# A change to a kernel

A Trainium2 kernel in Tile. Each change is traced through the code before it is run; then its result is given, and at the end why.

## The inputs

From the reference program:

~~~python
D_MODEL = 1024
BATCH = 1
SEQ = 512
DEPTH = 2
MIX_WIDTH = D_MODEL
RWKV_WIDTH = MIX_WIDTH // 2
HEAD_SIZE = 64
RWKV_HEADS = RWKV_WIDTH // HEAD_SIZE
DECAY_LORA = 64
AAA_LORA = 64
MV_LORA = 32
GATE_LORA = 128
RWKV_COLS = 3 * RWKV_WIDTH + DECAY_LORA + AAA_LORA + GATE_LORA
POOL_WIDTH = MIX_WIDTH - RWKV_WIDTH
POOL_WINDOWS = (2, 4, 8, 16)
POOL_GROUP = POOL_WIDTH // len(POOL_WINDOWS)
IN_COLS = RWKV_COLS + POOL_WIDTH
GN_EPS = 64e-5
NORM_EPS = 1e-6
N_KEYS = 128
N_EXPERTS = N_KEYS * N_KEYS
PEER_HEADS = 8
PEER_QDIM = 256
PEER_HALF = PEER_QDIM // 2
PEER_TOPK = 16
TOK_BLOCK = 128
kernel_name = "hybrid_rwkv7_pool_peer_adaln"
~~~

The reference program's inputs, by name, type and shape:

~~~text
x: float32 [1, 512, 1024]
c: float32 [1, 1024]
ada_w: float32 [2, 1024, 6144]
ada_b: float32 [2, 6144]
ln1_g: float32 [2, 1024]
w_in: float32 [2, 1024, 2304]
mu_shift: float32 [2, 1792]
w0: float32 [2, 512]
w_up: float32 [2, 64, 512]
a0: float32 [2, 512]
a_up: float32 [2, 64, 512]
g_up: float32 [2, 128, 512]
vres_down: float32 [1, 1024, 32]
vres_mu: float32 [1, 32]
vres_v0: float32 [1, 512]
vres_up: float32 [1, 32, 512]
k_k: float32 [2, 512]
k_a: float32 [2, 512]
r_k: float32 [2, 8, 64]
lnx_g: float32 [2, 512]
lnx_b: float32 [2, 512]
pool_w: float32 [2, 4, 128, 128]
pool_scale: float32 [2, 512]
w_out: float32 [2, 1024, 1024]
ln2_g: float32 [2, 1024]
peer_q: float32 [2, 1024, 2048]
peer_keys: float32 [2, 8, 2, 128, 128]
peer_u: float32 [2, 16384, 1024]
peer_v: float32 [2, 16384, 1024]
lnf_g: float32 [1024]
~~~

## The kernel

This version passes the check below. Parts that the changes do not touch are left out, as marked.

~~~python
import math
from contextlib import ExitStack
import numpy as np
import concourse.bass as bass
import concourse.tile as tile
from concourse import mybir
F32 = mybir.dt.float32
F32R = mybir.dt.float32r
F16 = mybir.dt.float16
I32 = mybir.dt.int32
U32 = mybir.dt.uint32
AF = mybir.ActivationFunctionType
ALU = mybir.AluOpType
PSUM = bass.MemoryType.PSUM
DRAM = bass.MemoryType.DRAM
P = 128
T = 512
NT = T // P
D = 1024
ND = D // P
L = 2
CH = 32
NCH = T // CH
CDEC = math.exp(-0.5)
NK = 128
TOPK = 16
NH = 8
GT = 1
TD = T - GT * P
NTD = NT - GT
SPILL = 64
GPRE = 48
NS0 = 6
GSP = 0.5
NROW = 6
AHEAD = 1
NWSP = 3
WAHEAD = 3
GSC = 4096.0
LAG = 2
S2 = 40
TB = 8
GB = 32
IG = 4
NEG = -3.0e38
NB = [TOPK // (a + 1) for a in range(TOPK)]
OFF = [sum(NB[:a]) for a in range(TOPK)]
NC = sum(NB)
VEC = [("ln1", 8), ("ln2", 8), ("adab", 48), ("mu", 14), ("vmu", 1), ("a0", 4), ("v0", 4), ("kk", 4), ("ka", 4),
       ("rk", 4), ("lng", 4), ("lnb", 4), ("psc", 4)]
VOFF = {}
_o = 0
for _n, _w in VEC:
    VOFF[_n] = (_o, _w)
    _o += _w
NVEC = _o
CONSTS = [("ident", 128), ("le", 128), ("lt", 128), ("bones", 128), ("iota", 128), ("cnt", 4 * 16), ("bmean", 128),
          ("hsel", 2), ("hmean", 2), ("one", 1)]
COFF = {}
_o = 0
for _n, _w in CONSTS:
    COFF[_n] = (_o, _w)
    _o += _w
NCONST = _o
SM_WUP, SM_AUP, SM_GUP, SM_VUP, SM_POOL = 0, 512, 1024, 512, 1536
NSM = 2048
def const_array():
# ... lines 68 to 70 left out
    c = {
# ... lines 72 to 77 left out
        "hmean": ((s // 64) == np.arange(2)[None, :]) / 64.0,
        "iota": np.broadcast_to(r[None, :], (P, P)),
        "cnt": np.broadcast_to(np.concatenate([1.0 / np.minimum(np.arange(1, 17), w) for w in (2, 4, 8, 16)])[None, :], (P, 64)),
        "bmean": ((s // 64) == (t // 64)) / 64.0,
    }
    return np.concatenate([np.asarray(c[n], np.float32) for n, _ in CONSTS], axis=1)
def body(ctx, tc, A, tap=None):
    nc = tc.nc
    V, S, G, TE = nc.vector, nc.scalar, nc.gpsimd, nc.tensor
    tap = tap or (lambda *a: None)
    pers = ctx.enter_context(tc.tile_pool(name="pers", bufs=1))
    st = ctx.enter_context(tc.tile_pool(name="st", bufs=3))
    hh = ctx.enter_context(tc.tile_pool(name="hh", bufs=16))
    s2 = ctx.enter_context(tc.tile_pool(name="s2", bufs=S2))
    pss = ctx.enter_context(tc.tile_pool(name="pss", bufs=2, space=PSUM))
    dr = ctx.enter_context(tc.tile_pool(name="dr", bufs=1, space=DRAM))
    cnt = [0]
    def nm(p):
        cnt[0] += 1
        return f"{p}{cnt[0]}"
    psp = [None]
    def bank(shape=(P, T)):
        return psp[0].tile(list(shape), F32, tag="ps", name=nm("ps"))
    def sbank(shape=(P, T)):
        return pss.tile(list(shape), F32, tag="pss", name=nm("pss"))
    def s2t(name, shape=(P, T), dt=F32):
        return s2.tile(list(shape), dt, tag="s2", name=nm(name))
    def hht(name, shape=(P, T), dt=F32R):
        return hh.tile(list(shape), dt, tag="hh", name=nm(name))
    ct = pers.tile([P, ND], F32, name="ct")
    nc.sync.dma_start(ct, A["cT"])
    sc_ = pers.tile([P, ND], F32, name="silu_c")
    S.activation(sc_, ct, AF.Sigmoid)
    V.tensor_tensor(sc_, sc_, ct, op=ALU.mult)
    const = pers.tile([P, NCONST], F32, name="const")
    nc.sync.dma_start(const, A["const"])
    def C(n):
        o, w = COFF[n]
        return const[:, o:o + w]
    ident = C("ident")
    epsn = pers.tile([P, 1], F32, name="epsn")
    V.memset(epsn, 1e-6)
    epsg = pers.tile([P, 1], F32, name="epsg")
    V.memset(epsg, 64e-5)
    vecs = []
    for l in range(L):
        v = pers.tile([P, NVEC], F32, name=f"vec{l}")
        nc.sync.dma_start(v, A["vec"][l])
        vecs.append(v)
    lnf = pers.tile([P, ND], F32, name="lnf")
    nc.sync.dma_start(lnf, A["lnf"])
    x = []
    for k in range(ND):
        x.append(s2t("x"))
        nc.sync.dma_start(x[k], A["xT"][:, k])
    mods = [pers.tile([P, 48], F32, name=f"mod{l}") for l in range(L)]
    A1 = [pers.tile([P, ND], F32, name=f"A1_{l}") for l in range(L)]
    A2 = [pers.tile([P, ND], F32, name=f"A2_{l}") for l in range(L)]
    def ada_acc(l, g, side=False, early=False):
        acc = s2t("acc")
        for q in range(4):
            w = [s2t("ada") for _ in range(2)] if early else st.tile([P, 2, T], F32, tag="raw", name=nm("raw"))
            if early:
                for kk in range(2):
                    nc.sync.dma_start(w[kk], A["ada"][l, g, q, :, kk])
            else:
                nc.sync.dma_start(w, A["ada"][l, g, q])
                w = [w[:, 0], w[:, 1]]
            for kk in range(2):
                k = 2 * q + kk
                if side:
                    S.activation(acc if k == 0 else w[kk], w[kk], AF.Copy, scale=sc_[:, k:k + 1])
                    if k > 0:
                        G.tensor_tensor(acc, acc, w[kk], op=ALU.add)
                elif k == 0:
                    V.tensor_scalar(acc, w[kk], sc_[:, 0:1], None, op0=ALU.mult)
                else:
                    V.scalar_tensor_tensor(acc, w[kk], sc_[:, k:k + 1], acc, op0=ALU.mult, op1=ALU.add)
        return acc
    def ada_mod(l, g, acc):
        pt = sbank((P, 4))
        for m in range(4):
            TE.matmul(pt[:, m:m + 1], acc[:, m * P:(m + 1) * P], C("one"), start=True, stop=True)
        o = VOFF["adab"][0]
        V.tensor_tensor(mods[l][:, 4 * g:4 * g + 4], pt, vecs[l][:, o + 4 * g:o + 4 * g + 4], op=ALU.add)
    def zipped(*lists):
        lists = [z for z in lists if z]
        n = max(len(z) for z in lists)
        done = [0] * len(lists)
        for i in range(n):
            for j, z in enumerate(lists):
                while done[j] < len(z) * (i + 1) // n:
                    z[done[j]]()
                    done[j] += 1
    def vec(l, n, i=0, w=1):
        o = VOFF[n][0]
        return vecs[l][:, o + i:o + i + w]
    def mod_scale(l, which):
        a, ln, off = (A1, "ln1", 8) if which == 1 else (A2, "ln2", 32)
        V.scalar_tensor_tensor(a[l], mods[l][:, off:off + 8], 1.0, vec(l, ln, 0, 8), op0=ALU.add, op1=ALU.mult)
    seq = []
    for l in range(L):
        seq += [(f"w_in{l}", n) for n in [12, 4, 5, 6, 7, 0, 1, 2, 3, 13] + [18] * l + [8, 9, 10, 11, 14, 15, 16, 17]]
        seq += [("w_out", l, n) for n in range(ND)]
        seq += [("peer_q", l, n) for n in range(16)]
        seq += [("uT", l, n) for n in range(NK)]
    ready, taken = [], [0]
    def split_next():
        i = len(ready)
        if i == len(seq):
            return
        src = A[seq[i][0]]
        for n in seq[i][1:]:
            src = src[n]
        raw = st.tile([P, D], F32, tag="raw", name=nm("raw"))
        nc.sync.dma_start(raw, src)
        w = st.tile([P, 2, D], F32R, tag="wsp", name=nm("wsp"), bufs=NWSP)
        S.activation(w[:, 0], raw, AF.Copy)
        (V if i % 2 else G).tensor_tensor(w[:, 1], raw, w[:, 0].bitcast(F32), op=ALU.subtract)
        ready.append(w)
    def weights(*key):
        i = taken[0]
        assert seq[i] == key, (seq[i], key)
        taken[0] += 1
        while len(ready) < min(i + WAHEAD, len(seq)):
            split_next()
        w, ready[i] = ready[i], None
        return w
    def mm3(pt, w, hs, order=range(ND)):
        n = 0
        for k in order:
            hi, lo = hs[k]
            wh, wl = w[:, 0, k * P:(k + 1) * P], w[:, 1, k * P:(k + 1) * P]
            for a, b in ((wh, hi), (wh, lo), (wl, hi)):
                TE.matmul(pt, a, b, start=(n == 0), stop=(n == 3 * ND - 1))
                n += 1
    def spread(cols, w):
        pt = bank((P, NT, P))
        if w > 1:
            ex = s2t("ex", (P, NT * w, P // w))
            S.activation(ex, cols.unsqueeze(2).to_broadcast([P, NT * w, P // w]), AF.Copy)
            ex = ex.rearrange("p a b -> p (a b)")
        for t in range(NT):
            lhs = cols[:, t:t + 1].to_broadcast([P, P]) if w == 1 else ex[:, t * P:(t + 1) * P]
            TE.matmul(pt[:, t], lhs, ident, start=True, stop=True)
        return pt.rearrange("p a b -> p (a b)")
    def rms_rstd():
        pts = [bank((P, 1)) for _ in range(NT)]
        for k in range(ND):
            sq = s2t("sq")
            S.activation(sq, x[k], AF.Square)
            for t in range(NT):
                TE.matmul(pts[t], sq[:, t * P:(t + 1) * P], C("one"), start=(k == 0), stop=(k == ND - 1))
        rs = s2t("rs", (P, NT))
        for t in range(NT):
            S.activation(rs[:, t:t + 1], pts[t], AF.Sqrt, bias=epsn, scale=1.0 / D)
        V.reciprocal(rs, rs)
        return spread(rs, 1)
    def norm_mod(scale, shift):
        rstd = rms_rstd()
        hs = []
        for k in range(ND):
            t = s2t("nt")
            V.scalar_tensor_tensor(t, x[k], scale[:, k:k + 1], rstd, op0=ALU.mult, op1=ALU.mult)
            hi, lo = hht("hi"), hht("lo")
            S.activation(hi, t, AF.Identity, bias=shift[:, k:k + 1])
            V.scalar_tensor_tensor(lo, t, shift[:, k:k + 1], hi.bitcast(F32), op0=ALU.add, op1=ALU.subtract)
            hs.append((hi, lo))
        return hs
    for g in range(4):
        ada_mod(0, g, ada_acc(0, g, early=True))
    mod_scale(0, 1)
    vfirst = dr.tile([4, P, T], F32, name="vfirst")
    gd = dr.tile([TD // GB, P, NK, GB], F32, name="gscr")
    xs = dr.tile([ND, P, T], F32, name="xs")
    def mixer(l):
        with ExitStack() as mctx:
            m = mctx.enter_context(tc.tile_pool(name=f"mix{l}", bufs=1))
            psp[0] = mctx.enter_context(tc.tile_pool(name=f"psm{l}", bufs=5, space=PSUM))
            psc = mctx.enter_context(tc.tile_pool(name=f"psc{l}", bufs=1, space=PSUM))
            ascr = dr.tile([4, 4 * NH, CH, CH], F32, name=f"ascr{l}")
            fscr = dr.tile([4, 4 * NH, CH, CH], F32, name=f"fscr{l}")
            sm = m.tile([P, NSM], F32, name="sm")
            nc.sync.dma_start(sm, A["small"][l])
            omu = m.tile([P, 15], F32, name="omu")
            o = VOFF["mu"][0]
            V.tensor_scalar(omu, vecs[l][:, o:o + 15], -1.0, 1.0, op0=ALU.mult, op1=ALU.add)
            omka = m.tile([P, 4], F32, name="omka")
            V.tensor_scalar(omka, vec(l, "ka", 0, 4), -1.0, 1.0, op0=ALU.mult, op1=ALU.add)
            Fb = m.tile([P, NH, NT, P], F32, name="Fb")
            G.memset(Fb, 0.0)
            Fi = m.tile([P, CH, CH], F32, name="Fi")
            G.memset(Fi, 0.0)
            G.memset(Fi.rearrange("p a b -> p (a b)")[:, 0:CH * CH:CH + 1], 1.0)
            def keep(n):
                return [m.tile([P, T], F32, name=f"{n}{p}") for p in range(4)]
            rt_, bv_ = keep("rt"), keep("bv")
            at_, bt_, kt_, v_ = ([None] * 4 for _ in range(4))
            PC = m.tile([P, 4, NCH], F32, name="PC")
            hs = norm_mod(A1[l], mods[l][:, 0:8])
            tap(f"h{l}", hs)
            def project(n):
                w = weights(f"w_in{l}", n)
                pt = sbank()
                mm3(pt, w, hs)
                return pt
            def shifted(n, out):
                pt = project(n)
                mi = n if n < 14 else 14
                S.activation(out, pt, AF.Identity, scale=omu[:, mi:mi + 1])
                V.scalar_tensor_tensor(out[:, 1:], pt[:, :T - 1], vec(l, "mu", mi), out[:, 1:], op0=ALU.mult, op1=ALU.add)
                return out
            def c3(z):
                return z.rearrange("p (c t) -> p c t", t=CH)
            def n3(z):
                return z.rearrange("p (n t) -> p n t", n=NT)
# ... lines 294 to 298 left out
            for t in range(NT):
# ... lines 300 to 302 left out
                S.activation(sg, pt, AF.Sigmoid)
                sig.append(sg)
            for p in range(4):
                pt = bank()
# ... lines 307 to 312 left out
            for p in range(4):
                ch = slice(p * P, (p + 1) * P)
                sq = s2t("sq")
                at_[p], kt_[p] = s2t("at"), s2t("kt")
                G.tensor_scalar(at_[p], ks[p], vec(l, "kk", p), None, op0=ALU.mult)
                G.tensor_tensor(sq, at_[p], at_[p], op=ALU.mult)
# ... lines 319 to 326 left out
                V.tensor_copy(PC[:, p], c3(Pd)[:, :, CH - 1])
                Pds.append(Pd)
            nrm = s2t("nrm", (P, 4, NT * 2))
            S.activation(nrm, nst, AF.Sqrt)
# ... lines 331 to 333 left out
            for p in range(4):
                k, a, at, Pd, Pi = ks[p], bt_[p], at_[p], Pds[p], kt_[p]
                V.tensor_tensor(at, at, spread(nrm[:, p], 2), op=ALU.mult)
                ka = s2t("ka")
                V.tensor_scalar(ka, a, vec(l, "ka", p), omka[:, p:p + 1], op0=ALU.mult, op1=ALU.add)
                V.tensor_tensor(a, a, at, op=ALU.mult)
                V.tensor_tensor(a, a, Pi, op=ALU.mult)
                V.scalar_tensor_tensor(c3(at)[:, :, 1:], c3(at)[:, :, 1:], -1.0, c3(Pd)[:, :, :CH - 1], op0=ALU.mult, op1=ALU.mult)
                V.tensor_scalar(c3(at)[:, :, 0:1], c3(at)[:, :, 0:1], -1.0, None, op0=ALU.mult)
                G.tensor_tensor(k, ka, k, op=ALU.mult)
                G.tensor_tensor(Pi, k, Pi, op=ALU.mult)
                for h in range(2):
# ... lines 346 to 348 left out
                    for t in range(NT):
                        ts_ = slice(t * P, (t + 1) * P)
                        TE.matmul(pt[:, t], at[hr, ts_], a[hr, ts_], start=True, stop=True)
                    for cc in range(4):
                        rows = slice(cc * CH, (cc + 1) * CH)
                        if h == 0:
                            S.activation(acmp[hd // 4][rows, hd % 4], pt[rows, :, rows], AF.Copy)
                        else:
                            V.tensor_copy(acmp[hd // 4][rows, hd % 4], pt[rows, :, rows])
                if p % 2 == 1:
# ... lines 359 to 362 left out
            Ai = m.tile([P, CH, CH], F32, name="Ai")
            nc.sync.dma_start(Ai, ascr.rearrange("c i t s -> (c i) t s"))
            HB = CH // 2
            pr = m.tile([P, 4, HB, HB], F32, name="prod")
# ... lines 367 to 369 left out
            def solve_row(t):
                for b in range(2):
                    o = b * HB
                    prt = pr.rearrange("p a b c -> p (a b c)")[:, b * t * t:(b + 1) * t * t].rearrange("p (a b) -> p a b", a=t)
                    V.tensor_tensor(prt, Fi[:, o:o + t, o:o + t], Ai[:, o + t:o + t + 1, o:o + t].to_broadcast([P, t, t]), op=ALU.mult)
                    V.tensor_reduce(Fi[:, o:o + t, o + t], prt, axis=mybir.AxisListType.X, op=ALU.add)
            def solve_off(q, dst, lhs, rhs):
                V.tensor_tensor(pr, lhs[:, q:q + 4].unsqueeze(2).to_broadcast([P, 4, HB, HB]), rhs.unsqueeze(1).to_broadcast([P, 4, HB, HB]), op=ALU.mult)
                V.tensor_reduce(dst[:, q:q + 4], pr, axis=mybir.AxisListType.X, op=ALU.add)
            def solve_out():
                nc.sync.dma_start(fscr.rearrange("c i t s -> (c i) t s"), Fi)
                for cc in range(4):
                    rows = slice(cc * CH, (cc + 1) * CH)
                    nc.sync.dma_start(Fb[rows, :, :, rows].rearrange("c h n t -> c (h n) t"), fscr[cc].rearrange("i c t -> c i t"))
            solve = [lambda t=t: solve_row(t) for t in range(1, HB)]
            for dst, lhs, rhs in ((zz, Fi[:, 0:HB, 0:HB], Ai[:, HB:, 0:HB]), (Fi[:, 0:HB, HB:], zz, Fi[:, HB:, HB:].rearrange("p u t -> p t u"))):
                solve += [lambda q=q, a=(dst, lhs, rhs): solve_off(q, *a) for q in range(0, HB, 4)]
            solve.append(solve_out)
            def r_tile(p):
                r = shifted(p, bv_[p])
                V.tensor_tensor(rt_[p], r, Pds[p], op=ALU.mult)
                V.scalar_tensor_tensor(r, r, vec(l, "rk", p), kps[p], op0=ALU.mult, op1=ALU.mult)
            def g_tile():
                shifted(13, gdt)
                S.activation(gdt, gdt, AF.Sigmoid)
            def lam_tile():
                vdt = shifted(18, s2t("vdt"))
                for p in range(4):
                    pt = bank()
                    TE.matmul(pt, sm[0:32, SM_VUP + p * P:SM_VUP + (p + 1) * P], vdt[0:32], start=True, stop=True)
                    lams.append(s2t("lam"))
                    S.activation(lams[p], pt, AF.Sigmoid, bias=vec(l, "v0", p))
            def v_tile(p):
                v = v_[p] = shifted(8 + p, s2t("v"))
                if l == 0:
                    nc.sync.dma_start(vfirst[p], v)
                else:
                    vf, lam = s2t("vf"), lams[p]
                    nc.sync.dma_start(vf, vfirst[p])
                    G.tensor_tensor(vf, vf, v, op=ALU.subtract)
                    G.tensor_tensor(vf, vf, lam, op=ALU.mult)
                    V.tensor_tensor(v, v, vf, op=ALU.add)
                pt = bank()
                TE.matmul(pt, C("bones"), bv_[p], start=True, stop=True)
                V.tensor_tensor(bv_[p], v, pt, op=ALU.mult)
            def pool_tile(g):
# ... lines 416 to 420 left out
                for i in range(g + 1):
                    s = 1 << i
                    acc = s2t("win")
                    S.activation(acc[:, 0:s], src[:, 0:s], AF.Copy)
                    G.tensor_tensor(acc[:, s:], src[:, s:], src[:, :T - s], op=ALU.add)
                    src = acc
                G.tensor_tensor(src[:, :w], src[:, :w], C("cnt")[:, g * 16:g * 16 + w], op=ALU.mult)
                G.tensor_tensor(src[:, :w], src[:, :w], d[:, :w], op=ALU.subtract)
                V.scalar_tensor_tensor(d[:, w:], src[:, w:], 1.0 / w, d[:, w:], op0=ALU.mult, op1=ALU.subtract)
                S.activation(d[:, :w], src[:, :w], AF.Copy)
                pin.append(d)
            lst = [lambda p=p: r_tile(p) for p in range(4)] + [g_tile] + ([lam_tile] if l > 0 else [])
            lst += [lambda p=p: v_tile(p) for p in range(4)]
            zipped(lst, solve)
            for g in range(4):
                pool_tile(g)
            ys = [None] * 8
            def pool_out(g):
                pt = psp[0].tile([P, T], F32, tag="ps", name=nm("ps"))
                TE.matmul(pt, sm[:, SM_POOL + g * P:SM_POOL + (g + 1) * P], pin[g], start=True, stop=True)
                hi, lo = hht("phi"), hht("plo")
                S.activation(hi, pt, AF.Copy, scale=vec(l, "psc", g))
                V.scalar_tensor_tensor(lo, pt, vec(l, "psc", g), hi.bitcast(F32), op0=ALU.mult, op1=ALU.subtract)
                ys[4 + g] = (hi, lo)
            nb = [0]
            def bank2(shape=(P, T)):
                nb[0] += 1
                return sbank(shape) if nb[0] % 4 == 0 else psp[0].tile(list(shape), F32, tag="ps", name=nm("ps"))
            def pair(p):
# ... lines 450 to 453 left out
                def scaled(n, src):
                    def f():
                        b = s2t(n)
                        V.tensor_tensor(c3(b), c3(src), PC[:, p].unsqueeze(2).to_broadcast([P, NCH, CH]), op=ALU.mult)
                        z[n] = b
                    return f
                def transposed(n, src, outs=None):
                    def f():
                        s_ = z[src] if isinstance(src, str) else src
                        pt = bank2((P, NT, P))
                        for t in range(NT):
                            TE.transpose(pt[:, t], s_[:, t * P:(t + 1) * P], ident)
                        if n == "AX":
                            for h in range(2):
                                z["AX", h] = q3("AX")
                                S.activation(z["AX", h][:, :, 0:64], pt[:, :, hrs[h]], AF.Copy)
                        else:
                            z[n] = q3(n)
                            S.activation(z[n], pt, AF.Copy)
                    return f
                def gram(n, h, lh, rh, mk):
                    def f():
                        pt = bank2((P, NT, P))
                        for t in range(NT):
                            ts_ = slice(t * P, (t + 1) * P)
                            TE.matmul(pt[:, t], lh[hrs[h], ts_], rh[hrs[h], ts_], start=True, stop=True)
                        z[n, h] = hht(n, (P, NT, P), F32)
                        V.tensor_tensor(z[n, h], pt, C(mk).unsqueeze(1).to_broadcast([P, NT, P]), op=ALU.mult)
                    return f
                def xm(h):
                    def f():
                        px = bank2((P, NT, 64))
                        for t in range(NT):
                            TE.matmul(px[:, t], z["ak", h][:, t], z["vT"][:, t, hrs[h]], start=True, stop=True)
                        S.activation(z["AX", h][:, :, 64:128], px, AF.Copy)
                    return f
                def wu(h):
                    def f():
                        if h == 0:
                            z["W"], z["U"] = q3("W"), q3("U")
                        pw = bank2((P, NT, P))
                        for t in range(NT):
                            TE.matmul(pw[:, t], Fb[:, 2 * p + h, t], z["AX", h][:, t], start=True, stop=True)
                        S.activation(z["W"][:, :, hrs[h]], pw[:, :, 0:64], AF.Copy)
                        S.activation(z["U"][:, :, hrs[h]], pw[:, :, 64:128], AF.Copy)
                    return f
                def rhat():
                    pr = bank2((P, NT, P))
                    for h in range(2):
                        for t in range(NT):
                            TE.matmul(pr[hrs[h], t], z["W"][:, t, hrs[h]], z["rb", h][:, t], start=True, stop=True)
                    V.tensor_tensor(n3(rt), pr, n3(rt), op=ALU.add)
                def gmat(cc):
                    def f():
                        rows = slice(cc * CH, (cc + 1) * CH)
                        pg = bank2((P, NT, P))
                        for t in range(NT):
                            TE.matmul(pg[:, t], z["W"][rows, t], z["bT"][rows, t], start=True, stop=True, tile_position=(cc * CH, 0))
                        z["G", cc] = q3("G")
                        V.tensor_tensor(z["G", cc], pg, C("bones").unsqueeze(1).to_broadcast([P, NT, P]), op=ALU.mult)
                    return f
                def hmat(cc):
                    def f():
                        rows = slice(cc * CH, (cc + 1) * CH)
                        ph = bank2((P, NT, 64))
                        for t in range(NT):
                            for h in range(2):
                                hr = hrs[h]
                                TE.matmul(ph[hr, t], z["bT"][rows, t, hr], z["U"][rows, t, hr], start=True, stop=False, tile_position=(cc * CH, h * 64))
                                TE.matmul(ph[hr, t], z["kT"][rows, t, hr], z["vT"][rows, t, hr], start=False, stop=True, tile_position=(cc * CH, h * 64))
                        if cc % 2 == 0:
                            z["H", cc // 2] = s2t("H", (P, 2, NT, 64))
                        S.activation(z["H", cc // 2][:, cc % 2], ph, AF.Copy)
                    return f
                def ypart():
                    py = bank2((P, NT, P))
                    for h in range(2):
                        for t in range(NT):
                            TE.matmul(py[hrs[h], t], z["U"][:, t, hrs[h]], z["rb", h][:, t], start=True, stop=False)
                            TE.matmul(py[hrs[h], t], z["vT"][:, t, hrs[h]], z["rkm", h][:, t], start=False, stop=True)
                    z["y"] = s2t("y")
                    S.activation(n3(z["y"]), py, AF.Copy)
                blocks = [scaled("bb", bt), scaled("kb", kt), transposed("vT", v), gram("ak", 0, kt, at, "lt"), gram("ak", 1, kt, at, "lt"),
                          transposed("AX", at), transposed("bT", "bb"), transposed("kT", "kb"), xm(0), xm(1),
                          gram("rb", 0, bt, rt, "le"), gram("rb", 1, bt, rt, "le"), wu(0), wu(1),
                          gram("rkm", 0, kt, rt, "le"), gram("rkm", 1, kt, rt, "le"),
                          gmat(0), hmat(0), gmat(1), hmat(1), gmat(2), hmat(2), gmat(3), hmat(3), rhat, ypart]
                def chain(c):
                    def f():
                        if c == 0:
                            z["M"] = [s2t("M", (P, 8, 64)) for _ in range(2)]
                            S.activation(z["M"][0][:, 1], z["H", 0][:, 0, 0], AF.Copy)
                            return
                        M = lambda i: z["M"][i // 8][:, i % 8]
                        hc = z["H", (c % 4) // 2][:, c % 2, c // 4]
                        pm = psc.tile([P, 64], F32, tag="psc", name=nm("psc"))
                        TE.matmul(pm, z["G", c % 4][:, c // 4], M(c), start=True, stop=True)
                        V.scalar_tensor_tensor(hc, M(c), PC[:, p, c:c + 1], hc, op0=ALU.mult, op1=ALU.add)
                        V.tensor_tensor(M(c + 1), hc, pm, op=ALU.add)
                    return f
                def yout():
                    y = z["y"]
                    py = bank2((P, NCH, CH))
                    V.memset(z["M"][0][:, 0], 0.0)
                    for h in range(2):
                        for c in range(NCH):
                            TE.matmul(py[hrs[h], c], z["M"][c // 8][hrs[h], c % 8], rt[hrs[h], c * CH:(c + 1) * CH], start=True, stop=True)
                    V.tensor_tensor(c3(y), c3(y), py, op=ALU.add)
                    tap(f"y{l}_{p}", y)
                def gn1():
# ... lines 564 to 576 left out
                def gn2():
                    y = z["y"]
                    V.tensor_tensor(y, y, spread(z["rs"], 2), op=ALU.mult)
                    V.scalar_tensor_tensor(y, y, vec(l, "lng", p), bv_[p], op0=ALU.mult, op1=ALU.add)
                    pt = bank2()
                    TE.matmul(pt, sm[:, SM_GUP + p * P:SM_GUP + (p + 1) * P], gdt, start=True, stop=True)
                    V.scalar_tensor_tensor(y, y, vec(l, "lnb", p), pt, op0=ALU.add, op1=ALU.mult)
                    hi, lo = hht("yhi"), hht("ylo")
                    S.activation(hi, y, AF.Copy)
                    V.tensor_tensor(lo, y, hi.bitcast(F32), op=ALU.subtract)
                    tap(f"yr{l}_{p}", y)
                    ys[p] = (hi, lo)
                return blocks, [chain(c) for c in range(NCH - 1)], [yout, gn1, gn2]
            ada = []
            if l == 0:
                accs = {}
                def ada_step(i, todo):
                    if i > 0:
                        ada_mod(*todo[i - 1], accs.pop(i - 1))
                    if i < len(todo):
                        accs[i] = ada_acc(*todo[i], side=i % 2 == 0)
                todo = [(0, g) for g in range(4, 10)]
                ada = [lambda i=i: ada_step(i, todo) for i in range(len(todo) + 1)]
            pt_ = [pair(p) for p in range(4)]
            n = len(ada) // 3
            zipped(pt_[0][0])
            zipped(pt_[1][0], pt_[0][1], ada[:n])
            zipped(pt_[2][0], pt_[1][1], pt_[0][2], ada[n:2 * n])
            zipped(pt_[3][0], pt_[2][1], pt_[1][2], ada[2 * n:])
            zipped(pt_[3][1], pt_[2][2], [lambda g=g: pool_out(g) for g in range(4)])
            zipped(pt_[3][2])
            if l == 0:
                mod_scale(0, 2)
            for n in range(ND):
                w = weights("w_out", l, n)
                xr = s2t("x")
                nc.sync.dma_start(xr, A["xT"][:, n] if l == 0 else xs[n])
                pt = sbank()
                mm3(pt, w, ys, (4, 5, 6, 7, 0, 1, 2, 3))
                V.scalar_tensor_tensor(xr, pt, mods[l][:, 16 + n:17 + n], xr, op0=ALU.mult, op1=ALU.add)
                x[n] = xr
            tap(f"x1_{l}", x)
    def peer(l):
        with ExitStack() as pctx:
            m = pctx.enter_context(tc.tile_pool(name=f"peer{l}", bufs=1))
            psp[0] = pctx.enter_context(tc.tile_pool(name=f"psp{l}", bufs=6, space=PSUM))
            hs = norm_mod(A2[l], mods[l][:, 24:32])
            hd = [(hi[:, P:], lo[:, P:]) for hi, lo in hs]
            hx = m.tile([P, D], F32, name="hx")
            sel = {n: m.tile([P, TD], F16, name=f"sel{n}") for n in ("i", "j", "g1", "g2")}
            gx = m.tile([P, P], F32, name="gx")
            ex = m.tile([P, P], I32, name="ex")
            dots = m.tile([P, P], F32, name="dots")
            wx = m.tile([P, P], F32, name="wx")
            gespill = dr.tile([SPILL, P, TD], F32, name=f"gespill{l}")
            last = {}
            def s_chunk(c):
                w = weights("uT", l, c)
                pt = sbank((P, TD))
                mm3(pt, w, hd)
                return pt
            held = []
            def s_spill():
                if held:
                    c, pt = held.pop()
                    ge = s2t("ge", (P, TD))
                    S.activation(ge, pt, AF.Gelu)
                    nc.sync.dma_start(gespill[c], ge)
            def s_ahead(c):
                pt = s_chunk(c)
                s_spill()
                held.append((c, pt))
            rows, rpool = {}, [None, 0]
            def gather_load(n):
                rows[n] = rpool[0].tile([P, D], F32, tag="row", name=nm("row"), bufs=rpool[1])
                G.indirect_dma_start(out=rows[n], out_offset=None, in_=A["u" if n < P else "v"],
                                     in_offset=bass.IndirectOffsetOnAxis(ap=ex[:, n % P:n % P + 1], axis=0))
            def gather_use(n, ox=None):
                e, row = n % P, rows.pop(n)
                if n < P:
                    V.scalar_tensor_tensor(row, row, 1.0, hx, op0=ALU.mult, op1=ALU.mult, accum_out=dots[:, e:e + 1])
                    if e % 32 == 31:
                        es = slice(e - 31, e + 1)
                        S.activation(wx[:, es], dots[:, es], AF.Gelu)
                        V.tensor_tensor(wx[:, es], wx[:, es], gx[:, es], op=ALU.mult)
                elif e == 0:
                    V.tensor_scalar(ox, row, wx[:, 0:1], None, op0=ALU.mult)
                else:
                    V.scalar_tensor_tensor(ox, row, wx[:, e:e + 1], ox, op0=ALU.mult, op1=ALU.add)
            def gather_step(n):
                if n < GPRE:
                    gather_load(n)
                if n > 0:
                    gather_use(n - 1)
            def upto(c):
                if c < 0:
                    return GPRE
                if c >= NK:
                    return 2 * P
                if c < SPILL:
                    return GPRE + int(GSP * (c + 1))
                g0 = GPRE + int(GSP * SPILL)
                return g0 + (2 * P - g0) * (c + 1 - SPILL) // (NK - SPILL)
            with ExitStack() as rctx:
                rt = rctx.enter_context(tc.tile_pool(name=f"route{l}", bufs=1))
                rpool[:] = rt, 3
                SV = [s2t("SV", (P, NH, 2, TOPK)) for _ in range(NT)]
                SF = [s2t("SF", (P, NH, 2, TOPK)) for _ in range(NT)]
                iot = rt.tile([P, NK, TB], F16, name="iot")
                G.tensor_copy(iot, C("iota").unsqueeze(2).to_broadcast([P, NK, TB]))
                keys = []
                for q in range(4):
                    kq = s2t("keys", (P, 4, P))
                    nc.sync.dma_start(kq, A["keysT"][l, :, q * 4:(q + 1) * 4])
                    keys.append(kq)
                def top16(vals, pos, src):
                    V.max(vals[..., 0:8], src)
                    V.max_index(pos[..., 0:8], vals[..., 0:8], src)
                    w = s2t("tw", (P, src.shape[-1]))
                    V.match_replace(w, vals[..., 0:8], src, NEG)
                    V.max(vals[..., 8:16], w)
                    V.max_index(pos[..., 8:16], vals[..., 8:16], w)
                queries = []
                def project_q(hp):
                    pt = sbank()
                    mm3(pt, weights("peer_q", l, hp), hs)
                    qT = s2t("qT")
                    S.activation(qT, pt, AF.Copy)
                    queries.append((hp, qT))
                def score():
                    hp, qT = queries.pop(0)
                    pt = bank((P, NT, NK))
                    for t in range(NT):
                        TE.matmul(pt[:, t], qT[:, t * P:(t + 1) * P], keys[hp // 4][:, hp % 4], start=True, stop=True)
                    sc = s2t("sc", (P, NT, NK))
                    S.activation(sc, pt, AF.Copy)
                    si = s2t("si", (P, NT, TOPK), U32)
                    for t in range(NT):
                        top16(SV[t][:, hp // 2, hp % 2], si[:, t], sc[:, t])
                    for t in range(NT):
                        V.tensor_copy(SF[t][:, hp // 2, hp % 2], si[:, t])
                def hx_half(q):
                    pt = bank((P, 4, P))
                    for kq in range(4):
                        k = q * 4 + kq
                        hf = s2t("hf", (P, P))
                        G.tensor_tensor(hf, hs[k][0][:, 0:P].bitcast(F32), hs[k][1][:, 0:P].bitcast(F32), op=ALU.add)
                        TE.transpose(pt[:, kq], hf, ident)
                    S.activation(hx[:, q * T:(q + 1) * T], pt.rearrange("p a b -> p (a b)"), AF.Copy)
                def route(t):
                    z = {}
                    junk = s2t("junk", (P, NC))
                    def cands():
                        z["cv"], z["id"] = s2t("cv", (P, NH, NC)), s2t("cid", (P, NH, NC))
                        z["r"] = s2t("r", (P, 4, NH, TOPK))
                        V.tensor_scalar(SF[t][:, :, 0], SF[t][:, :, 0], float(NK), None, op0=ALU.mult)
                        for src, dst in ((SV[t], z["cv"]), (SF[t], z["id"])):
                            z0, z1 = src[:, :, 0], src[:, :, 1]
                            for a in range(8):
                                V.tensor_tensor(dst[:, :, OFF[a]:OFF[a] + NB[a]], z1[:, :, 0:NB[a]],
                                                z0[:, :, a:a + 1].to_broadcast([P, NH, NB[a]]), op=ALU.add)
                            V.tensor_tensor(dst[:, :, OFF[8]:NC], z0[:, :, 8:16], z1[:, :, 0:1].to_broadcast([P, NH, 8]), op=ALU.add)
                    def pick(h):
                        CV, CP, CF, EF = (z["r"][:, q, h] for q in range(4))
                        top16(CV, CP.bitcast(U32), z["cv"][:, h])
                        V.tensor_copy(CF, CP.bitcast(U32))
                        for k in range(TOPK):
                            V.scalar_tensor_tensor(junk, C("iota")[:, 0:NC], CF[:, k:k + 1], z["id"][:, h], op0=ALU.is_equal, op1=ALU.mult,
                                                   accum_out=EF[:, k:k + 1])
                    def gates():
                        CV, EF = z["r"][:, 0], z["r"][:, 3]
                        EI = s2t("EI", (P, 3, P), I32)
                        V.tensor_copy(EI[:, 0], EF.rearrange("p a b -> p (a b)"))
                        mx = s2t("mx", (P, NH, 1))
                        V.tensor_copy(mx, CV[:, :, 0:1])
                        V.tensor_tensor(CV, CV, mx.to_broadcast([P, NH, TOPK]), op=ALU.subtract)
                        S.activation(CV, CV, AF.Exp)
                        if t == 0:
                            V.tensor_scalar(ex, EI[:, 0], float(l * NK * NK), None, op0=ALU.add)
                        else:
                            V.tensor_scalar(EI[:, 1], EI[:, 0], 7, None, op0=ALU.logical_shift_right)
                            V.tensor_scalar(EI[:, 2], EI[:, 0], NK - 1, None, op0=ALU.bitwise_and)
                            z["ij"] = s2t("ijf", (P, 2, P))
                            V.tensor_copy(z["ij"], EI[:, 1:3])
                        V.tensor_reduce(mx, CV, axis=mybir.AxisListType.X, op=ALU.add)
                        V.reciprocal(mx, mx)
                        dst = gx.rearrange("p (a b) -> p a b", a=NH) if t == 0 else CV
                        V.tensor_tensor(dst, CV, mx.to_broadcast([P, NH, TOPK]), op=ALU.mult)
                    def spread_sel():
                        if t == 0:
                            return
                        pt = bank((P, 3, P))
                        for q, src in enumerate((z["ij"][:, 0], z["ij"][:, 1], z["r"][:, 0].rearrange("p a b -> p (a b)"))):
                            TE.transpose(pt[:, q], src, ident)
                        ts_ = slice((t - 1) * P, t * P)
                        V.tensor_copy(sel["i"][:, ts_], pt[:, 0])
                        V.tensor_copy(sel["j"][:, ts_], pt[:, 1])
                        gT = s2t("gT", (P, P))
                        V.tensor_scalar(gT, pt[:, 2], GSC, None, op0=ALU.mult)
                        V.tensor_copy(sel["g1"][:, ts_], gT)
                        V.tensor_tensor(gT, gT, sel["g1"][:, ts_], op=ALU.subtract)
                        V.tensor_copy(sel["g2"][:, ts_], gT)
                    return [cands] + [lambda h=h: pick(h) for h in range(NH)] + [gates], spread_sel
                gbs, ohr, pend = {}, [], []
                def onehot(b):
                    if not ohr:
                        ohr.extend([[s2t("oh", (P, NK, TB), F16) for _ in range(4)] for _ in range(3)])
                    oj, oi, x1, x2 = ohr[b % 3]
                    t0 = b * TB
                    def bc(n):
                        return sel[n][:, t0:t0 + TB].unsqueeze(1).to_broadcast([P, NK, TB])
                    V.tensor_tensor(oi, iot, bc("i"), op=ALU.is_equal)
                    G.tensor_tensor(x2, oi, bc("g2"), op=ALU.mult)
                    V.tensor_tensor(x1, oi, bc("g1"), op=ALU.mult)
                    V.tensor_tensor(oj, iot, bc("j"), op=ALU.is_equal)
                    onehot_mm()
                    pend.append(b)
                def onehot_mm():
                    if not pend:
                        return
                    b = pend.pop()
                    oj, oi, x1, x2 = ohr[b % 3]
                    t0 = b * TB
                    if t0 % GB == 0:
                        gbs[0] = rt.tile([P, NK, GB], F32, tag="gb", name=nm("gb"), bufs=2)
                    gb = gbs[0]
                    for t4 in range(TB // 4):
                        pt = bank((P, 4, NK))
                        for tt in range(4):
                            for q, xg in enumerate((x1, x2)):
                                TE.matmul(pt[:, tt], oj[:, :, t4 * 4 + tt], xg[:, :, t4 * 4 + tt], start=(q == 0), stop=(q == 1))
                        o = t0 % GB + t4 * 4
                        S.activation(gb[:, :, o:o + 4].rearrange("p i t -> p t i"), pt, AF.Copy, scale=1.0 / GSC)
                    if t0 % GB == GB - TB:
                        nc.sync.dma_start(gd[t0 // GB], gb)
                for hp in range(16):
                    project_q(hp)
                    if hp > 0:
                        score()
                    if hp in (4, 8):
                        hx_half(hp // 4 - 1)
                r = [route(t) for t in range(NT)]
                main = [score] + r[0][0] + r[1][0] + [r[1][1]]
                for t in range(1, NT):
                    oh = [lambda b=b: onehot(b) for b in range((t - 1) * P // TB, t * P // TB)]
                    nx = r[t + 1][0] + [r[t + 1][1]] if t + 1 < NT else []
                    for i in range(len(oh)):
                        main.append(oh[i])
                        if nx:
                            main.append(nx.pop(0))
                    main += nx
                main.append(onehot_mm)
                sl = [lambda c=c: s_ahead(c) for c in range(SPILL)]
                gs = [lambda n=n: gather_step(n) for n in range(GPRE + 1)] if GPRE else []
                zipped(main[:11], sl[:NS0])
                zipped(main[11:], sl[NS0:], gs)
                s_spill()
            dp = pctx.enter_context(tc.tile_pool(name=f"dense{l}", bufs=1))
            rpool[:] = dp, NROW
            acc = [[bank() for _ in range(2)] for _ in range(NTD)]
            ox = dp.tile([P, D], F32, name="ox")
            NG = TD // GB
            g8 = [None, None]
            adas = []
            wgr = [[s2t("wg", (P, TD), F32R) for _ in range(2)] for _ in range(3)]
            vvr = [[[s2t("vv", (P, T), F32R) for _ in range(2)] for _ in range(2)] for _ in range(3)]
            ger = [s2t("ge", (P, TD)) for _ in range(4)]
            def front(c):
                if c % IG == 0:
                    for q in range(2):
                        g8[q] = dp.tile([P, NG // 2, IG, GB], F32, tag="g8", name=nm("g8"), bufs=3)
                        nc.sync.dma_start(g8[q], gd[q * NG // 2:(q + 1) * NG // 2, :, c:c + IG].rearrange("th j i t -> j th i t"))
                if l == 0 and c % 8 == 4 and c // 8 < 14:
                    todo = [(0, 10), (0, 11)] + [(1, g) for g in range(12)]
                    adas.append((*todo[c // 8], ada_acc(*todo[c // 8])))
                if c % 8 == 6 and adas:
                    ada_mod(*adas.pop())
                    if c // 8 == 13:
                        mod_scale(1, 1)
                        mod_scale(1, 2)
                if c < SPILL:
                    ge = ger[c % 4]
                    nc.sync.dma_start(ge, gespill[c])
                else:
                    ge = ger[c % 4]
                    S.activation(ge, s_chunk(c), AF.Gelu)
                for q in range(2):
                    gq = ge[:, q * TD // 2:(q + 1) * TD // 2].rearrange("p (a b) -> p a b", b=GB)
                    V.tensor_tensor(gq, gq, g8[q][:, :, c % IG], op=ALU.mult)
# ... lines 866 to 868 left out
            def values(c):
                raw = st.tile([P, D], F32, tag="raw", name=nm("raw"))
                nc.sync.dma_start(raw, A["v"][l * NK * NK + c * NK:l * NK * NK + (c + 1) * NK])
                vv = vvr[c % 3]
                vlo = [None, None]
                for q in range(2):
                    S.activation(vv[0][q], raw[:, q * T:(q + 1) * T], AF.Copy)
                    vlo[q] = (V, G)[q].tensor_tensor(vv[1][q], raw[:, q * T:(q + 1) * T], vv[0][q].bitcast(F32), op=ALU.subtract)
                return vlo
            def gathers(c, vlo):
                with tc.issue_after(vlo[1].ins):
                    for n in range(upto(c - 1), upto(c)):
                        gather_load(n)
                with tc.issue_after(vlo[0].ins):
                    for n in range(max(GPRE, upto(c - 1) - LAG), upto(c) - LAG):
                        gather_use(n, ox)
            def back(c):
                wg, vv = wgr[c % 3], vvr[c % 3]
                for t in range(NTD):
                    ts_ = slice(t * P, (t + 1) * P)
                    for a, b in ((0, 0), (0, 1), (1, 0)):
                        for d2 in range(2):
                            TE.matmul(acc[t][d2], wg[a][:, ts_], vv[b][d2], start=(c == 0 and a == 0 and b == 0), stop=(c == NK - 1 and a == 1))
# ... lines 892 to 902 left out
            for t in range(NTD):
                o = [s2t("o") for _ in range(2)]
                S.activation(o[0], acc[t][0], AF.Copy)
                V.tensor_copy(o[1], acc[t][1])
                outs.append(o)
            for n in range(ND):
                pt = bank((P, NT, P))
                for t in range(NT):
                    TE.transpose(pt[:, t], outs[t][n // 4][:, (n % 4) * P:(n % 4 + 1) * P], ident)
                V.scalar_tensor_tensor(x[n], pt.rearrange("p a b -> p (a b)"), mods[l][:, 40 + n:41 + n], x[n], op0=ALU.mult, op1=ALU.add)
                if l + 1 < L:
                    nc.sync.dma_start(xs[n], x[n])
# ... lines 915 to 918 left out
    psp[0] = ctx.enter_context(tc.tile_pool(name="psf", bufs=6, space=PSUM))
# ... lines 920 to 924 left out
def lay_out(i):
    f = lambda n: np.asarray(i[n])
    tiles = lambda w: np.ascontiguousarray(w.reshape(ND, P, -1, P).transpose(2, 1, 0, 3).reshape(-1, P, ND * P))
    cols = lambda v: v.reshape(-1, P).T
    a = {"const": const_array()}
    a["xT"] = f("x")[0].T.reshape(ND, P, T).transpose(1, 0, 2)
# ... lines 931 to 934 left out
    for l in range(L):
# ... lines 936 to 946 left out
        if l > 0:
            vmu[:32] = f("vres_mu")[l - 1]
            v0 = f("vres_v0")[l - 1]
            s[0:32, SM_VUP:SM_VUP + T] = f("vres_up")[l - 1]
            w = np.concatenate([w, f("vres_down")[l - 1], np.zeros((D, P - 32), np.float32)], axis=1)
        d["vmu"], d["v0"] = vmu, v0
        vec.append(np.concatenate([cols(d[n]) for n, _ in VEC], axis=1))
        small.append(s)
        a[f"w_in{l}"] = tiles(w)
    a["vec"], a["small"] = np.stack(vec), np.stack(small)
# ... lines 957 to 963 left out
def kernel(**inputs):
# ... lines 965 to 968 left out
    aps = {n: nc.dram_tensor(n, a.shape, mybir.dt.from_np(a.dtype), kind="ExternalInput").ap() for n, a in arrays.items()}
    aps["out"] = nc.dram_tensor("out", (P, ND, T), F32, kind="ExternalOutput").ap()
# ... lines 971 to 977 left out
~~~

## The check

Each version is built for the chip and then run in the instruction-level simulator with its race detector on. The run must end, and the outputs must be finite and agree with the reference within bounds. A version can fail by a data race, a semaphore race, a deadlock, NaN or inf, wrong values, a read of memory that it has not written, or a refusal by the build. The simulator fills memory that was never written with NaN and refuses most reads of bytes that still belong to an earlier tile. Tile gives a tile its slot at its first write; tiles of one tag take their slots in the order in which the code first writes them, while other ready work may be reordered; a deadlock over slots is found when the kernel is built.

## Change 1, to the kernel above

~~~diff
--- before.py
+++ after.py
@@ -30,7 +30,7 @@
 NTD = NT - GT
 SPILL = 64
 GPRE = 48
-NS0 = 6
+WC, WP, WG, WT, WO = 3.0, 2.8, 3.0, 1.0, 1.9
 GSP = 0.5
 NROW = 6
 AHEAD = 1
@@ -167,6 +167,15 @@
         for i in range(n):
             for j, z in enumerate(lists):
                 while done[j] < len(z) * (i + 1) // n:
+                    z[done[j]]()
+                    done[j] += 1
+    def blend(main, *lists):
+        total, done, at = sum(w for w, _ in main), [0] * len(lists), 0.0
+        for w, f in main:
+            f()
+            at += w
+            for j, z in enumerate(lists):
+                while done[j] < int(len(z) * at / total + 1e-6):
                     z[done[j]]()
                     done[j] += 1
     def vec(l, n, i=0, w=1):
@@ -725,7 +734,6 @@
                     S.activation(hx[:, q * T:(q + 1) * T], pt.rearrange("p a b -> p (a b)"), AF.Copy)
                 def route(t):
                     z = {}
-                    junk = s2t("junk", (P, NC))
                     def cands():
                         z["cv"], z["id"] = s2t("cv", (P, NH, NC)), s2t("cid", (P, NH, NC))
                         z["r"] = s2t("r", (P, 4, NH, TOPK))
@@ -736,14 +744,24 @@
                                 V.tensor_tensor(dst[:, :, OFF[a]:OFF[a] + NB[a]], z1[:, :, 0:NB[a]],
                                                 z0[:, :, a:a + 1].to_broadcast([P, NH, NB[a]]), op=ALU.add)
                             V.tensor_tensor(dst[:, :, OFF[8]:NC], z0[:, :, 8:16], z1[:, :, 0:1].to_broadcast([P, NH, 8]), op=ALU.add)
+                    late = []
+                    def settle():
+                        for h, q, eq in late:
+                            V.tensor_reduce(z["r"][:, 3, h, q:q + 8], eq, axis=mybir.AxisListType.X, op=ALU.add)
+                        late.clear()
                     def pick(h):
-                        CV, CP, CF, EF = (z["r"][:, q, h] for q in range(4))
+                        CV, CP, CF = (z["r"][:, q, h] for q in range(3))
                         top16(CV, CP.bitcast(U32), z["cv"][:, h])
                         V.tensor_copy(CF, CP.bitcast(U32))
-                        for k in range(TOPK):
-                            V.scalar_tensor_tensor(junk, C("iota")[:, 0:NC], CF[:, k:k + 1], z["id"][:, h], op0=ALU.is_equal, op1=ALU.mult,
-                                                   accum_out=EF[:, k:k + 1])
+                        settle()
+                        for q in range(0, TOPK, 8):
+                            eq = s2t("eq", (P, 8, NC))
+                            V.tensor_tensor(eq, C("iota")[:, 0:NC].unsqueeze(1).to_broadcast([P, 8, NC]),
+                                            CF[:, q:q + 8].unsqueeze(2).to_broadcast([P, 8, NC]), op=ALU.is_equal)
+                            G.tensor_tensor(eq, eq, z["id"][:, h].unsqueeze(1).to_broadcast([P, 8, NC]), op=ALU.mult)
+                            late.append((h, q, eq))
                     def gates():
+                        settle()
                         CV, EF = z["r"][:, 0], z["r"][:, 3]
                         EI = s2t("EI", (P, 3, P), I32)
                         V.tensor_copy(EI[:, 0], EF.rearrange("p a b -> p (a b)"))
@@ -815,21 +833,22 @@
                         score()
                     if hp in (4, 8):
                         hx_half(hp // 4 - 1)
-                r = [route(t) for t in range(NT)]
-                main = [score] + r[0][0] + r[1][0] + [r[1][1]]
+                def steps(t):
+                    a, b = route(t)
+                    return [(WC, a[0])] + [(WP, f) for f in a[1:-1]] + [(WG, a[-1]), (WT, b)]
+                main = [(WP, score)] + steps(0) + steps(1)
                 for t in range(1, NT):
-                    oh = [lambda b=b: onehot(b) for b in range((t - 1) * P // TB, t * P // TB)]
-                    nx = r[t + 1][0] + [r[t + 1][1]] if t + 1 < NT else []
+                    oh = [(WO, lambda b=b: onehot(b)) for b in range((t - 1) * P // TB, t * P // TB)]
+                    nx = steps(t + 1) if t + 1 < NT else []
                     for i in range(len(oh)):
                         main.append(oh[i])
                         if nx:
                             main.append(nx.pop(0))
                     main += nx
-                main.append(onehot_mm)
+                main.append((0.5, onehot_mm))
                 sl = [lambda c=c: s_ahead(c) for c in range(SPILL)]
                 gs = [lambda n=n: gather_step(n) for n in range(GPRE + 1)] if GPRE else []
-                zipped(main[:11], sl[:NS0])
-                zipped(main[11:], sl[NS0:], gs)
+                blend(main, sl, gs)
                 s_spill()
             dp = pctx.enter_context(tc.tile_pool(name=f"dense{l}", bufs=1))
             rpool[:] = dp, NROW
~~~

### Trace

1. The diff, hunk by hunk.
 - Constants: `NS0` goes; `WC, WP, WG, WT, WO` arrive as floats.
 - Helper: `blend(main, *lists)` paces the side lists by accumulated weight.
 - `route`: the `junk` tile (tag s2) goes.
 - `pick` and `gates`: the 16 accumulating picks become two `eq` tiles (tag s2, [P, 8, NC]), a Vector compare, a GpSimd multiply and a Vector reduce held back in `late`. The reduce writes plane 3 of `z["r"]`.
 - Driver: `steps(t)` returns weighted pairs, `main` becomes a list of pairs, and the two `zipped` calls become `blend(main, sl, gs)`. This moves the emission of `s_ahead` and `gather_step` relative to the route steps, and so the reads of `ex`, `hx`, `gx` and `dots`.

2. Shapes of the new pick. `NB` is 16, 8, 5, 4, 3, 2, 2, 2 and then eight ones, so `NC` is 50. An `eq` tile is 8*50*4 = 1600 bytes, under the 2048 bytes of a [P, 512] float32 slot. `C("iota")[:, 0:NC].unsqueeze(1)` broadcasts to [P, 8, 50], and so does `CF[:, q:q + 8].unsqueeze(2)`. `z["id"][:, h]` is [P, 50] and broadcasts the same way. The reduce over X gives [P, 8], which matches `z["r"][:, 3, h, q:q + 8]`. All operands are in SBUF, as the GpSimd multiply needs.

3. Is every part of EF written before `gates` reads it? `pick(0)` finds `late` empty and appends (0, 0) and (0, 8). `pick(1)` settles those, then appends its own. `pick(7)` settles h = 6. `gates` begins with `settle()`, which reduces h = 7 before `V.tensor_copy(EI[:, 0], EF...)`. The list is local to each `route(t)`, so routes cannot mix. All 128 columns are covered, and Tile orders the GpSimd write before the Vector reduce. This closes at the `settle()` in `gates`.

4. Does the value stay correct? The candidate position is unique, so each eq row has a single one, multiplied by the id and summed with zeros. Ids are at most 16383, exact in float32.

5. Do the s2 slots suffice? In the one-hot phase with route 2, `x` holds 8, `SV` and `SF` of routes 2 and 3 hold 4, and the one-hot ring holds 12, giving 24. Add `cv`, `cid` and `r` (3), up to four `eq`, one `tw`, one `ge`, and a few of `EI`, `mx`, `ijf` and `gT`. That is about 36 of 40. Each `eq` is released by a reduce that depends only on earlier work, so no cycle over slots appears.

6. Does `blend` exhaust its lists? One route weighs 3.0 + 8*2.8 + 3.0 + 1.0 = 29.4. The total is 2.8 + 4*29.4 + 48*1.9 + 0.5 = 212.1. At the end `at / total` is 1 up to rounding, and the 1e-6 covers it: all 64 of `sl` and all 49 of `gs` run.

7. Order of the main steps. `a` has ten entries: `cands`, eight picks and `gates`. `steps` keeps them in order with `spread_sel` last. `steps(1)` ends before the first `onehot`. The eleven entries of `steps(2)` are popped between the sixteen one-hots of t = 1, so `sel` for t = 2 is ready before its use. The default `b=b` keeps the index.

8. When do the gathers now start? Previously `zipped(main[:11], sl[:NS0])` ran `score`, `cands(0)`, eight picks and `gates(0)` with no `gs`. Now `gs` is paced from the first item. Running it by hand:
 - After `score`, at = 2.8: int(49*2.8/212.1) = int(0.647) = 0 gathers; `sl` gives int(0.845) = 0.
 - After `cands(0)`, at = 5.8: int(1.340) = 1, so `gather_step(0)` is emitted.
 - After `pick(1)`, at = 11.4: int(2.634) = 2.
 - After `pick(7)`, at = 28.2: int(6.515) = 6.
 - After `gates(0)`, at = 31.2: int(7.208) = 7.

9. What does `gather_step(0)` read? `gather_load(0)` issues `G.indirect_dma_start` with `in_offset=bass.IndirectOffsetOnAxis(ap=ex[:, n % P:n % P + 1], axis=0)`. The tile is `ex = m.tile([P, P], I32, name="ex")`, allocated per layer. Its only printed writer is `V.tensor_scalar(ex, EI[:, 0], float(l * NK * NK), None, op0=ALU.add)` in `gates` of t = 0. That line is traced nine main items' worth after the first chance, at 31.2 against 5.8.

10. Can dependency tracking rescue this? Tile orders accesses by the order in which the code writes them. A read written first gets no dependency on a later write; the later write must instead wait for the read. So loads 0 to 5 take their offsets from `ex` before anything has put bytes there, on every schedule. Nothing else in the printed lines initialises `ex`.

11. The other reads of the early gathers. `hx` is filled by `hx_half(0)` and `hx_half(1)` at hp 4 and 8, before `blend`. `gx` is first read in `gather_use(31)`, emitted with `gather_step(32)` at 33/49 of 212.1, about 143, long after `gates(0)`. `s_ahead(0)` follows all sixteen `peer_q` weights, so the `seq` assertion holds. Only `ex` is early.

12. Weighing. The new pick arithmetic, the weights order and the slot count come out sound as far as the printed lines show. The certain fault is the read of `ex` by gathers 0 to 5 in layer 0, before `gates(0)` writes it. The expected failure is a read of unwritten memory. If the unset tile got through, the offsets would be junk and index rows outside the table, which belongs to the same class. A build refusal over a tile with no slot at its first read is the lesser alternative, and wrong values come after that.

Verdict before the run: it reads memory that it has not written, or goes out of bounds (chance of passing: 3 in 100).

### Result

The version read memory that it had not written, or went out of bounds.

~~~text
RuntimeError: Attempt to read data for sbuf tensor ex_3397 (id: 431) accessed memory that's potentially conflicting with
  - sm_250 (line 269, 
~~~

## Why change 1 failed

Another version passed the same check. Against the failing version:

~~~diff
--- before.py
+++ after.py
@@ -836,7 +836,8 @@
                 def steps(t):
                     a, b = route(t)
                     return [(WC, a[0])] + [(WP, f) for f in a[1:-1]] + [(WG, a[-1]), (WT, b)]
-                main = [(WP, score)] + steps(0) + steps(1)
+                steps0 = [(WP, score)] + steps(0)
+                main = steps0 + steps(1)
                 for t in range(1, NT):
                     oh = [(WO, lambda b=b: onehot(b)) for b in range((t - 1) * P // TB, t * P // TB)]
                     nx = steps(t + 1) if t + 1 < NT else []
@@ -848,7 +849,11 @@
                 main.append((0.5, onehot_mm))
                 sl = [lambda c=c: s_ahead(c) for c in range(SPILL)]
                 gs = [lambda n=n: gather_step(n) for n in range(GPRE + 1)] if GPRE else []
-                blend(main, sl, gs)
+                n0 = len(steps0)
+                w0, w1 = sum(w for w, _ in main[:n0]), sum(w for w, _ in main[n0:])
+                n1 = round(len(sl) * w0 / (w0 + w1))
+                blend(main[:n0], sl[:n1])
+                blend(main[n0:], sl[n1:], gs)
                 s_spill()
             dp = pctx.enter_context(tc.tile_pool(name=f"dense{l}", bufs=1))
             rpool[:] = dp, NROW
~~~

The fault is a read of `ex` before its first write. The failing driver calls `blend(main, sl, gs)`, which paces the gathers from the first route item. The weights total 2.8 + 4*29.4 + 48*1.9 + 0.5 = 212.1. After `cands` of route 0 the sum is 5.8, and int(49*5.8/212.1) = 1, so `gather_step(0)` is traced. Its `gather_load(0)` takes its offsets from `ex[:, n % P:n % P + 1]`. The only writer, `V.tensor_scalar(ex, EI[:, 0], ...)` in `gates` at t == 0, comes at 31.2. By then loads 0 to 5 are traced.

The deciding rule comes from the code order and the stated check: a read traced before a write gets no dependency on it, and the simulator refuses most reads of bytes that still belong to an earlier tile. The message fits: `ex_3397` conflicts with `sm_250`, the mixer's `sm` tile.

In the original kernel `zipped(main[:11], sl[:NS0])`, which carries no `gs` and ends with `gates` of route 0, gave the protection. The repair restores it: `blend(main[:n0], sl[:n1])` runs 12 items, 32.2 of weight, with 10 chunks and no gathers. `gs` starts only in the second blend. This is a cure.

A chip would be harmed too (not run): leftover bytes would serve as row indices, so `dots` 0 to 5 would come from wrong rows, or the gather would leave the table.

The trace in hindsight. The forecast was right, and by the real cause. Steps 8 to 10 decided it: pacing the gathers from the first item, finding the sole writer of `ex`, and seeing that a later write gives an earlier read no order.

Recounted: `NC` 50, route weight 29.4, total 212.1, gathers 1, 2, 6 and 7 at 5.8, 11.4, 28.2 and 31.2, and `gather_step(32)` near 143. 

The result settles how the tile with no slot at its first read is met: a refused read, where step 12 left a build refusal open. The pass of the repaired version, which keeps the `eq` picks and the weights, supports steps 2 to 7, but of the slots it shows only that 40 cause no deadlock when the kernel is built, not the estimate of about 36; it is no chip run. No second fault was named.

To carry over. When a change repaces interleaved work lists, compute for each side list the earliest main item after which it can start, and check that the item writing its inputs, here `gates` of route 0 for `ex`, is traced before that point.
